# A change to a kernel

A Trainium2 kernel in Tile for eight cores. Each change is traced through the code before it is run; then its result is given, and at the end why.

## The inputs

From the reference program:

~~~python
D_MODEL = 1024
BATCH = 1
SEQ = 256
DEPTH = 2
D_MIX = D_MODEL
GLA_HEADS = 4
GLA_DV = D_MIX // 2 // GLA_HEADS
GLA_DK = GLA_DV // 2
GLA_RANK = 16
GLA_GATE_NORM = 16.0
HG_HEADS = 4
HG_DK = 128
HG_DV = D_MIX // 2 // HG_HEADS
CHUNK = 64
D_FF_DENSE = 2816
N_EXPERTS = 8
TOP_K = 2
D_FF_EXPERT = 3584
PLE_DIM = 256
EPS = 1e-6
HEAD_EPS = 1e-5
F_MIN = 1e-6
GLA_QK = GLA_HEADS * GLA_DK
GLA_V = GLA_HEADS * GLA_DV
HG_K = HG_HEADS * HG_DK
HG_V = HG_HEADS * HG_DV
IN_SPLIT_SIZES = (GLA_QK, GLA_QK, GLA_V, GLA_V, GLA_RANK, GLA_RANK,
                  HG_K, HG_K, HG_K, HG_V, HG_V)
D_IN_PROJ = sum(IN_SPLIT_SIZES)
kernel_name = "hybrid_gla_hgrn2_moe_bidir_encoder"
_drawn_inputs = setup_float32
def setup_float32(seed: int = 0) -> dict:
    key = jax.random.key(0)
    ks = jax.random.split(key, 24)
    f32 = jnp.float32
    def nrm(k, shape, fan_in):
        return jax.random.normal(k, shape, f32) * (fan_in ** -0.5)
    def gain(k, shape):
        return 1.0 + 0.05 * jax.random.normal(k, shape, f32)
    n_dense = (DEPTH + 1) // 2
    n_moe = DEPTH // 2
    return {
        "x": jax.random.normal(ks[0], (BATCH, SEQ, D_MODEL), f32),
        "p": jax.random.normal(ks[1], (DEPTH, BATCH, SEQ, PLE_DIM), f32),
        "w_in": nrm(ks[2], (DEPTH, D_MODEL, D_IN_PROJ), D_MODEL),
        "gla_wg2": nrm(ks[3], (DEPTH, 2, GLA_RANK, GLA_QK), GLA_RANK),
        "gla_bg": 0.1 * jax.random.normal(ks[4], (DEPTH, 2, GLA_QK), f32),
        "hg_lb_logits": jax.random.normal(ks[5], (DEPTH, 2, HG_K), f32),
        "gla_onorm": gain(ks[6], (DEPTH, GLA_DV)),
        "hg_onorm": gain(ks[7], (DEPTH, HG_DV)),
        "w_out": nrm(ks[8], (DEPTH, D_MIX, D_MODEL), D_MIX),
        "norm_mix": gain(ks[9], (DEPTH, D_MODEL)),
        "norm_ffn": gain(ks[10], (DEPTH, D_MODEL)),
        "w_dense_gate": nrm(ks[11], (n_dense, D_MODEL, D_FF_DENSE), D_MODEL),
        "w_dense_up": nrm(ks[12], (n_dense, D_MODEL, D_FF_DENSE), D_MODEL),
        "w_dense_down": nrm(ks[13], (n_dense, D_FF_DENSE, D_MODEL), D_FF_DENSE),
        "w_router": nrm(ks[14], (n_moe, D_MODEL, N_EXPERTS), D_MODEL),
        "w_exp_gate": nrm(ks[15], (n_moe, N_EXPERTS, D_MODEL, D_FF_EXPERT), D_MODEL),
        "w_exp_up": nrm(ks[16], (n_moe, N_EXPERTS, D_MODEL, D_FF_EXPERT), D_MODEL),
        "w_exp_down": nrm(ks[17], (n_moe, N_EXPERTS, D_FF_EXPERT, D_MODEL), D_FF_EXPERT),
        "w_ple_proj": nrm(ks[18], (DEPTH, PLE_DIM, D_MODEL), PLE_DIM),
        "w_ple_gate": nrm(ks[19], (DEPTH, D_MODEL, D_MODEL), D_MODEL),
        "norm_ple": gain(ks[20], (DEPTH, D_MODEL)),
        "norm_final": gain(ks[21], (D_MODEL,)),
    }
def setup_float32(seed=0):
    import zlib
    import numpy as np
    out = dict(_drawn_inputs(seed))
    spreads = {}
    factors = {}
    for name, (base, spread) in spreads.items():
        noise = np.random.default_rng([zlib.crc32(name.encode()), seed]).standard_normal(out[name].shape)
        drawn = base * np.exp(spread * noise) if base else spread * noise
        out[name] = __import__('jax').numpy.asarray(drawn.astype(out[name].dtype))
    for name, factor in factors.items():
        out[name] = (out[name] * factor).astype(out[name].dtype)
    return out
def setup_inputs():
    return {k: jnp.asarray(v).astype(jnp.bfloat16) for k, v in setup_float32(0).items()}
~~~

## The kernel

This version passes the check below. Parts that the changes do not touch are left out, as marked.

~~~python
import numpy as np
import concourse.bass as bass
from concourse import mybir
BF = mybir.dt.bfloat16
F32 = mybir.dt.float32
AF = mybir.ActivationFunctionType
ALU = mybir.AluOpType
EX = ("core_a", "core_b", "hbm")
GROUPS = [list(range(8))]
D = 1024
HALVES = (64, 32, 16, 8, 4)
def input_shard_spec():
    return {
        "w_dense_gate": (None, None, EX),
        "w_dense_up": (None, None, EX),
        "w_dense_down": (None, EX, None),
        "w_exp_gate": (None, EX, None, None),
        "w_exp_up": (None, EX, None, None),
        "w_exp_down": (None, EX, None, None),
    }
def _decay_consts():
    T = 256
    s = np.arange(T)[:, None]
    t = np.arange(T)[None, :]
    def level(h):
        a = (t // (2 * h)) * 2 * h
        up = t >= a + h
        return np.where(up, (s >= a + h) & (s <= t), (s > t) & (s <= a + h - 1)).astype(np.float32)
    def pair(h):
        return ((s // (2 * h) == t // (2 * h)) & (s % (2 * h) < h) & (t % (2 * h) >= h)).astype(np.float32)
    r = (t // 4) * 4 + 1
    diag = ((s > r) & (s <= t)).astype(np.float32) - ((s > t) & (s <= r)).astype(np.float32)
    lv = [level(h) for h in HALVES]
    m = [pair(h) for h in HALVES] + [((s // 4 == t // 4) & (s <= t)).astype(np.float32)]
    cross = level(128)
    out = []
    for d in range(2):
        f = (lambda a: a) if d == 0 else (lambda a: a[::-1, ::-1])
        lo = lambda a: f(a)[:128, :128]
        hi = lambda a: f(a)[128:, 128:]
        cols = [lo(-diag), lo(cross)] + [lo(a) for a in lv] + [lo(diag)]
        cols += [lo(-diag), hi(cross), lo(lv[0]), lo(lv[1])]
        cols += [lo(a) for a in m[:4]]
        for j in range(2):
            cols += [np.full((128, 128), float(j != d), np.float32), lo(m[4]), lo(m[5])]
        on = np.ones((128, 128), np.float32)
        on[:, 0] = d == 0
        on[:, 1] = d == 1
        cols += [on]
        out.append(np.concatenate(cols, axis=1))
    return np.stack(out)
def kernel(tc, ins, outs):
# ... lines 53 to 56 left out
    NPL = 23
    CAP = 96
# ... lines 59 to 61 left out
    iotc = nc.inline_tensor(np.tile(np.arange(256, dtype=np.float32), (128, 1)), name="iota_const")
# ... lines 63 to 73 left out
    ):
        nc.scalar.preload_act_table_set("natural_log_exp_and_others")
        jobs = []
        def dma(out, in_):
            jobs.append((out, in_))
        def issue(n=None, after=None):
            for i in range(len(jobs) if n is None else n):
                o, a = jobs.pop(0)
                d = nc.sync.dma_start(out=o, in_=a)
                if i == 0 and after is not None:
                    tc.add_manual_dep(
                        d.ins, after.ins.name, mybir.DependencyInfo(mybir.DependencyClass.Sync, mybir.DependencyReason.DATA), reason="loads beside the exchange"
                    )
        sdma = nc.scalar.dma_start
        def yone():
            return pp.tile([128, 512], F32, name="y", tag="y", bufs=2)
        def one():
            return pp.tile([128, 512], F32, name="b", tag="b", bufs=6)
        recv_o = [keep.tile([128, 8, 3, 32], BF, name=f"recv_o{l}") for l in range(2)]
        recv_v = [keep.tile([128, 8, 8, 32], BF, name="recv_v")] * 2
        recv_p = [keep.tile([128, 8, 8, 32], BF, name="recv_p")] * 2
        recv_u = keep.tile([128, 8, 8, 32], BF, name="recv_u")
        recv_f = recv_u[:].rearrange("p k r t -> p k (r t)")
        xt = wk.tile([128, 2, 1024], BF, name="xt", tag="t4a")
        nc.sync.dma_start(out=xt[:, 0, :], in_=ins["x"][0, 0:128, :])
        sdma(out=xt[:, 1, :], in_=ins["x"][0, 128:256, :])
        def load_win(l):
            w = wp.tile([128, 8, 784], BF, name="win", tag="win")
            src = ins["w_in"][l].rearrange("(k p) c -> p k c", p=128)
            segs = [
                (0, 16, 1536 + dirn * 16),
                (144, 128, 2080 + head * 128 + dirn * 512),
                (16, 64, 256 + head * 64),
                (80, 64, head * 64),
                (272, 128, 1568 + head * 128),
                (656, 128, 1024 + head * 128 + dirn * 2592),
                (400, 128, 512 + head * 128),
                (528, 128, 3104 + head * 128),
            ]
            g2 = wp.tile([128, 64], BF, name="wg2", tag="wg2")
            for i, (o, n, c) in enumerate(segs):
                dma(out=w[:, :, o : o + n], in_=src[:, :, bass.ds(c, n)])
                if i == 1:
                    dma(out=g2[0:16, :], in_=ins["gla_wg2"][l, bass.ds(dirn, 1), :, bass.ds(head * 64, 64)].rearrange("o r c -> (o r) c"))
                    dma(out=g2[16:17, :], in_=ins["gla_bg"][l, bass.ds(dirn, 1), bass.ds(head * 64, 64)])
            return w, g2
        def load_square(name, l, tag):
            w = wp.tile([128, 8, 1024], BF, name=tag, tag=tag)
            src = ins[name][l].rearrange("(k p) c -> p k c", p=128)
            for i in range(4):
                dma(out=w[:, 2 * i : 2 * i + 2, :], in_=src[:, 2 * i : 2 * i + 2, :])
            return w
        def load_ple(l):
            pj = wp.tile([128, 2, 1024], BF, name="wplp", tag="wplp")
            dma(out=pj[:], in_=ins["w_ple_proj"][l].rearrange("(k p) c -> p k c", p=128))
            return load_square("w_ple_gate", l, "wple"), pj
        idn = keep.tile([128, 128], BF, name="idn")
        sdma(out=idn[:], in_=eye[:, :])
        rows = keep.tile([128, 128], BF, name="rows")
        wide = keep.tile([128, 512], BF, name="wide")
# ... lines 134 to 146 left out
        dc = keep.tile([128, NPL, 128], BF, name="dc")
        dma(out=dc[:], in_=dcon[bass.ds(dirn, 1)].rearrange("o s (a t) -> (o s) a t", t=128))
        xown = wk.tile([32, 1024], BF, name="xown", tag="hid")
        dma(out=xown[:], in_=ins["x"][0, bass.ds(pid * 32, 32), :])
        pown = wk.tile([32, 2, 256], BF, name="pown", tag="st")
        dma(out=pown[:], in_=ins["p"][:, 0, bass.ds(pid * 32, 32), :].rearrange("l t c -> t l c"))
        lbrows = keep.tile([1, 2, 128], BF, name="lbrows")
        lbcols = keep.tile([2, 128], BF, name="lbcols")
        lsrc = ins["hg_lb_logits"][:, bass.ds(dirn, 1), bass.ds(head * 128, 128)]
        dma(out=lbcols[:], in_=lsrc.rearrange("l o c -> (l o) c"))
        dma(out=lbrows[:], in_=lsrc.rearrange("l o c -> o l c"))
        sel = keep.tile([128, 8], F32, name="sel")
        dma(out=sel[:], in_=selc[bass.ds(pid, 1)].rearrange("o p e -> (o p) e"))
        wr = keep.tile([128, 8, 8], BF, name="wr")
        dma(out=wr[:], in_=ins["w_router"][0].rearrange("(k p) e -> p k e", p=128))
        tri = keep.tile([128, 128], BF, name="tri")
        dma(out=tri[:], in_=tric[:, :])
        iot = keep.tile([128, 256], F32, name="iot")
        dma(out=iot[:], in_=iotc[:, :])
        wout0 = load_square("w_out", 0, "wout")
        wdg = wp.tile([128, 8, 352], BF, name="wdg")
        dma(out=wdg[:], in_=ins["w_dense_gate"][0].rearrange("(k p) f -> p k f", p=128))
        wdu = wp.tile([128, 8, 352], BF, name="wdu")
        dma(out=wdu[:], in_=ins["w_dense_up"][0].rearrange("(k p) f -> p k f", p=128))
        wdd = wp.tile([128, 3, 1024], BF, name="wdd")
        dma(out=wdd[:, 0:2, :], in_=ins["w_dense_down"][0, 0:256, :].rearrange("(k p) c -> p k c", p=128))
        dma(out=wdd[0:96, 2, :], in_=ins["w_dense_down"][0, 256:352, :])
        issue()
        ones = keep.tile([128, 128], BF, name="ones")
        nc.vector.memset(ones[:], 1.0)
        onesd = keep.tile([128, 128], BF, name="onesd")
        nc.vector.memset(onesd[:], 1.0 / 1024)
        onesv = keep.tile([128, 128], BF, name="onesv")
        nc.vector.memset(onesv[:], 1.0 / 128)
        epsD = keep.tile([128, 1], F32, name="epsD")
        nc.vector.memset(epsD[:], 1e-6)
        epsH = keep.tile([128, 1], F32, name="epsH")
        nc.vector.memset(epsH[:], 1e-5)
        vecs = keep.tile([128, 128], F32, name="vecs")
        mixw = keep.tile([128, 16], F32, name="mixw")
        def warm(n):
            p = one()
            for i in range(n):
                nc.tensor.matmul(p[:], onesd[:], wide[:], start=True, stop=True)
        nmix = lambda l, k: mixw[:, 8 * l + k : 8 * l + k + 1]
        nffn = lambda l: vecs[:, 16 + 8 * l : 24 + 8 * l]
        nple = lambda l: vecs[:, 32 + 8 * l : 40 + 8 * l]
        nfin = vecs[:, 48:56]
        def rstd_of(ps, eps, dst, scale=1.0):
            nc.scalar.activation(dst, ps, AF.Ln, bias=eps, scale=scale)
            nc.scalar.activation(dst, dst, AF.Exp, scale=-0.5)
        ss = wk.tile([128, 2], F32, name="ss")
        junk = wk.tile([128, 1024], BF, name="junk", tag="t2a")
        junk2 = wk.tile([128, 1024], BF, name="junk2", tag="t4c")
        warm(26)
# ... lines 202 to 205 left out
        rs = wk.tile([128, 2], F32, name="rs")
        rstd_of(ss[:], epsD[:], rs[:], scale=1.0 / 1024)
        nc.vector.tensor_copy(mixw[:], pt[:, 0:16])
        xs = wk.tile([128, 2, 1024], BF, name="xs", tag="t4c")
        for j in range(2):
            nc.vector.tensor_scalar(xs[:, j, :], xt[:, j, :], rs[:, j : j + 1], None, ALU.mult)
        uT = wk.tile([128, 8, 256], BF, name="uT", tag="t4b")
# ... lines 213 to 220 left out
        hres = keep.tile([128, 8, 32], F32, name="hres")
        hf = hres[:].rearrange("p k t -> p (k t)")
        pT = keep.tile([128, 2, 2, 32], BF, name="pT")
        lbc = keep.tile([128, 4], F32, name="lbc")
        lbt = keep.tile([128, 4, 128], F32, name="lbt")
        def own_tokens():
            pt = one()
            for k in range(8):
                nc.tensor.matmul(pt[:, 32 * k : 32 * k + 32], xown[:, 128 * k : 128 * k + 128], idn[0:32, 0:32], start=True, stop=True)
            nc.vector.tensor_copy(hf, pt[:, 0:256])
            pt = one()
            for l in range(2):
                for k in range(2):
                    c = 32 * (2 * l + k)
                    nc.tensor.matmul(pt[:, c : c + 32], pown[:, l, 128 * k : 128 * k + 128], idn[0:32, 0:32], start=True, stop=True)
            nc.scalar.copy(pT[:].rearrange("p a b t -> p (a b t)"), pt[:, 0:128])
        def lower_bounds():
            pt = one()
            nc.tensor.matmul(pt[:, 0:2], lbcols[:], idn[0:2, 0:2], start=True, stop=True)
            nc.vector.tensor_copy(lbc[:, 2:4], pt[:, 0:2])
            nc.vector.tensor_tensor(lbc[:, 0:1], lbc[:, 2:3], lbc[:, 3:4], ALU.subtract)
            nc.vector.tensor_scalar(lbc[:, 0:1], lbc[:, 0:1], 40.0, -40.0, ALU.min, ALU.max)
            nc.scalar.activation(lbc[:, 1:2], lbc[:, 0:1], AF.Exp)
            nc.vector.tensor_scalar(lbc[:, 2:3], lbc[:, 1:2], 1.0, None, ALU.add)
            nc.vector.reciprocal(lbc[:, 2:3], lbc[:, 2:3])
            nc.vector.tensor_tensor(lbc[:, 3:4], lbc[:, 1:2], lbc[:, 2:3], ALU.mult)
            pt = one()
            nc.tensor.matmul(pt[:, 0:256], ones[0:1, :], lbrows[:].rearrange("p a b -> p (a b)"), start=True, stop=True)
            nc.vector.tensor_copy(lbt[:, 0:2, :].rearrange("p a b -> p (a b)"), pt[:, 0:256])
            nc.vector.tensor_tensor(lbt[:, 0, :], lbt[:, 0, :], lbt[:, 1, :], ALU.subtract)
            nc.vector.tensor_scalar(lbt[:, 0, :], lbt[:, 0, :], 40.0, -40.0, ALU.min, ALU.max)
            nc.scalar.activation(lbt[:, 1, :], lbt[:, 0, :], AF.Exp)
            nc.vector.tensor_scalar(lbt[:, 2, :], lbt[:, 1, :], 1.0, None, ALU.add)
            nc.vector.reciprocal(lbt[:, 2, :], lbt[:, 2, :])
            nc.vector.tensor_tensor(lbt[:, 3, :], lbt[:, 1, :], lbt[:, 2, :], ALU.mult)
        def local_norm(wvec, dst):
            sq = wk2.tile([128, 8, 32], BF, name="sq")
            nc.vector.tensor_tensor(sq[:], hres[:], hres[:], ALU.mult)
            p = one()
            for k in range(8):
                nc.tensor.matmul(p[:, 0:32], onesd[:], sq[:, k, :], start=k == 0, stop=k == 7)
            rr = wk2.tile([128, 32], F32, name="rr")
            rstd_of(p[:, 0:32], epsD[:], rr[:])
            hw = wk2.tile([128, 8, 32], F32, name="hw")
            nc.gpsimd.tensor_tensor(hw[:], hres[:], wvec.unsqueeze(2).to_broadcast([128, 8, 32]), ALU.mult)
            return nc.vector.tensor_tensor(dst, hw[:], rr[:].unsqueeze(1).to_broadcast([128, 8, 32]), ALU.mult)
        def mixer(l, u, win, g2, wout):
            mm = nc.tensor.matmul
            as3 = lambda a: a.rearrange("p (s t) -> p s t", t=32)
            send = wk2.tile([128, 8, 3, 32], BF, name="send")
# ... lines 271 to 277 left out
            glr = wk2.tile([32, 256], BF, name="glr")
# ... lines 279 to 289 left out
            gm = wk2.tile([128, 3, 128], F32, name="gm")
# ... lines 291 to 294 left out
            gg = wk2.tile([128, 2, 64], BF, name="gg")
            nc.vector.tensor_tensor(gg[:].rearrange("p a b -> p (a b)"), gm[:, 0, :], gm[:, 2, :], ALU.subtract)
            zz = [wk.tile([128, 1024], F32, name=n, tag=n) for n in ("z", "e", "sg")]
            z, e, sg = zz
            gh = wk2.tile([128, 2, 128], BF, name="gh")
# ... lines 300 to 306 left out
            else:
                nc.scalar.activation(sg[:, t4], sg[:, t4], AF.Exp, scale=-1.0)
                s3 = sg[:, t4].rearrange("p (a b) -> p a b", a=2)
                nc.vector.tensor_tensor(s3, s3, lbt[:, 3:4, :].to_broadcast([128, 2, 128]), ALU.mult)
                nc.vector.tensor_tensor(s3, s3, lbt[:, 2:3, :].to_broadcast([128, 2, 128]), ALU.add)
                nc.vector.tensor_scalar(sg[:, t4], sg[:, t4], 1e-6, None, ALU.max)
                nc.scalar.activation(ghf, sg[:, t4], AF.Ln)
            gkq = wk2.tile([128, 3, 128], BF, name="gkq")
            nc.vector.tensor_copy(gkq[:, 0:2, :].rearrange("p a b -> p (a b)"), pk[:, 0:256])
            nc.scalar.activation(gkq[:, 2, :], pk[:, 256:384], AF.Copy, scale=0.125)
            pf = one()
            for o, c0 in ((0, 144), (256, 272)):
                for k in range(8):
                    mm(pf[:, o : o + 256], win[:, k, c0 : c0 + 128], u(k), start=k == 0, stop=k == 7)
            hq = wk2.tile([128, 256], BF, name="hq")
            hk = wk2.tile([128, 256], BF, name="hk")
# ... lines 323 to 330 left out
            def exps(pes, lw, j, n, pos):
                mm(pes[0], lw, dc[:, 0:4, :] if j == 0 else dc[:, 8:12, :], start=True, stop=True, **pos)
                mm(pes[1], lw, dc[:, 4:8, :], start=True, stop=True, **pos)
            pe = [yone(), yone()]
            for j in range(2):
                exps([p[64 * j : 64 * j + 64, :] for p in pe], gg[:, j, :], j, 64, dict(tile_position=(0, 64 * j)))
            for j in range(2):
                mm(pk[64 * j : 64 * j + 64, 384:512], gg[:, 1 - j, :], dc[:, 9 if j == 0 else 1, :], start=True, stop=True, tile_position=(0, 64 * j))
            ee = wk2.tile([128, 8, 128], BF, name="ee", bufs=3)
            for i in range(2):
                nc.scalar.activation(ee[:, 4 * i : 4 * i + 4, :].rearrange("p a b -> p (a b)"), pe[i][:], AF.Exp, scale=1.0 / 16)
            ex = wk2.tile([128, 128], BF, name="ex")
            nc.scalar.activation(ex[:], pk[:, 384:512], AF.Exp, scale=1.0 / 16)
            ehg = []
            for j in range(2):
                pe = [yone(), yone()] if j else [one(), one()]
                exps([p[:] for p in pe], gh[:, j, :], j, 128, {})
                eh = wk2.tile([128, 8, 128], BF, name="ee", bufs=3)
# ... lines 349 to 351 left out
            qt = wk2.tile([128, 1, 7, 128], BF, name="qt")
            kt = wk2.tile([128, 1, 7, 128], BF, name="kt")
            kx = wk2.tile([128, 128], BF, name="kx")
            b7 = [128, 7, 128]
            nc.vector.tensor_tensor(qt[:, 0], ee[:, 1:8, :], gkq[:, 2:3, :].to_broadcast(b7), ALU.mult)
            nc.vector.tensor_tensor(kt[:, 0], ee[:, 0:7, :], gkq[:, 0:1, :].to_broadcast(b7), ALU.mult)
            nc.gpsimd.tensor_tensor(kx[:], ex[:], gkq[:, 1, :], ALU.mult)
            pv = one()
            for j in range(2):
                for k in range(8):
                    mm(pv[:, 256 * j : 256 * j + 256], u(k, j), win[:, k, 400:656], start=k == 0, stop=k == 7)
            vv = wk2.tile([128, 2, 256], BF, name="vv")
            nc.scalar.copy(vv[:].rearrange("p a b -> p (a b)"), pv[:])
            pr = one()
            for k in range(8):
                mm(pr[:, 0:256], win[:, k, 656:784], u(k), start=k == 0, stop=k == 7)
            qt2 = wk2.tile([128, 2, 7, 128], BF, name="qt2")
            kt2 = wk2.tile([128, 2, 7, 128], BF, name="kt2")
            def planes(j):
                sl = slice(128 * j, 128 * j + 128)
                nc.vector.tensor_tensor(qt2[:, j], ehg[j][:, 1:8, :], hq[:, sl].unsqueeze(1).to_broadcast(b7), ALU.mult)
                nc.vector.tensor_tensor(kt2[:, j], ehg[j][:, 0:7, :], hk[:, sl].unsqueeze(1).to_broadcast(b7), ALU.mult)
            pl = [(2, 1), (3, 2), (4, 3), (5, 4), (6, 5), (0, 6)]
            def scores(kx_, kk, qq, sm, j):
                p1 = one()
                p2 = one()
                mm(p2[:, 0:128], kx_, qq(0), start=True, stop=True)
                for i in range(2):
                    mm(p2[:, 128 + 128 * i : 256 + 128 * i], kk(pl[4 + i][0]), qq(pl[4 + i][1]), start=True, stop=True)
                for i in range(4):
                    mm(p1[:, 128 * i : 128 * i + 128], kk(pl[i][0]), qq(pl[i][1]), start=True, stop=True)
                raw = wk2.tile([128, 3, 128], BF, name="raw", bufs=2)
                nc.scalar.copy(raw[:].rearrange("p a b -> p (a b)"), p2[:, 0:384])
                nc.gpsimd.tensor_tensor(sm[:, j, 4:7, :], raw[:], dc[:, 16 + 3 * j : 19 + 3 * j, :], ALU.mult)
                nc.vector.tensor_tensor(sm[:, j, 0:4, :], p1[:].rearrange("p (a b) -> p a b", b=128), dc[:, 12:16, :], ALU.mult)
                return p2
            def attend(kind, p2, sm, j):
                vo = 128 * kind
                o = p2[:, 384:512]
                for i in range(7):
                    mm(o, vv[:, 1 - j if i == 4 else j, vo : vo + 128], sm[:, j, i, :], start=i == 0, stop=i == 6)
                return nc.scalar.copy(send[:, 4 * j : 4 * j + 4, kind, :], as3(o))
            sm = [wk2.tile([128, 2, 7, 128], BF, name=f"sm{i}", tag=f"sm{i}") for i in range(2)]
# ... lines 395 to 397 left out
            pg = [sg0(0), sg0(1)]
            planes(0)
            planes(1)
            nc.vector.tensor_scalar(z[:, t1], pr[:, 0:256], -44.0, None, ALU.max)
# ... lines 402 to 404 left out
            if l == 0:
                head_gains()
# ... lines 407 to 419 left out
            o = wk2.tile([128, 4, 2, 32], F32, name="osum")
            arrived["o%d" % l] = nc.vector.tensor_tensor(o[:], rv[:, :, 0, 0:2, :], rv[:, :, 1, 0:2, :], ALU.add)
            osq = wk2.tile([128, 256], BF, name="osq")
# ... lines 423 to 426 left out
            rr = wk2.tile([128, 256], F32, name="rr2")
# ... lines 428 to 430 left out
            y = wk2.tile([128, 4, 2, 32], BF, name="y")
# ... lines 432 to 437 left out
        def ple(l, w, pj):
            u3 = wk2.tile([128, 8, 32], BF, name="u3")
            pr = one()
            mm = nc.tensor.matmul
            for m in range(8):
                for c in range(2):
                    mm(pr[:, 32 * m : 32 * m + 32], pj[:, c, 128 * m : 128 * m + 128], pT[:, l, c, :], start=c == 0, stop=c == 1)
            prs = wk2.tile([128, 256], F32, name="prs", tag="osum")
            nc.scalar.activation(prs[:], pr[:, 0:256], AF.Copy, scale=0.5)
            local_norm(nple(l), u3[:])
            nc.scalar.preload_act_table_set("silu_and_others")
            pg = one()
            for m in range(8):
                for c in range(8):
                    mm(pg[:, 32 * m : 32 * m + 32], w[:, c, 128 * m : 128 * m + 128], u3[:, c, :], start=c == 0, stop=c == 7)
            gz = wk2.tile([128, 256], F32, name="gz")
            nc.scalar.activation(gz[:], pg[:, 0:256], AF.Tanh, scale=0.5)
            nc.scalar.preload_act_table_set("natural_log_exp_and_others")
            nc.vector.scalar_tensor_tensor(gz[:], gz[:], 1.0, prs[:], ALU.add, ALU.mult)
            nc.vector.tensor_tensor(hf, hf, gz[:], ALU.add)
        arrived = {}
        def gather(dst, src, name, pat="R p f -> S p R f", between=None):
            cc.remote_dma_broadcast_einops(dst, src, remote_sem=sem[name], repeat=pat)
            if between:
                between()
            cc.wait_inc(sem[name], 16, acquire=[dst])
        def glu(dst, pg, n, parts):
            eg = wk2.tile([128, 256], F32, name="eg", bufs=2)
            P = slice(0, parts)
            nc.scalar.activation(eg[P, 0:n], pg[P, 0, :], AF.Silu)
            return nc.vector.tensor_tensor(dst, eg[P, 0:n], pg[P, 1, :], ALU.mult)
        def fold_partials(l, part, between=None):
            cc.remote_dma_broadcast_einops(recv_p[l][:].rearrange("p r a b -> p r (a b)"), part, remote_sem=sem["p%d" % l], rearrange="R p S f -> S p R f")
            if between:
                between()
            cc.wait_inc(sem["p%d" % l], 16, acquire=[recv_p[l][:]])
            p = one()
            for r in range(8):
                arrived["p%d" % l] = nc.tensor.matmul(p[:, 0:256], idn[:], recv_p[l][:, r].rearrange("p a b -> p (a b)"), start=r == 0, stop=r == 7)
            nc.vector.tensor_tensor(hf, hf, p[:, 0:256], ALU.add)
        wrow = [keep.tile([128, 1], F32, name=f"wrow{l}") for l in range(2)]
        fwdcol = keep.tile([128, 1], F32, name="fwdcol")[:]
        bwdcol = keep.tile([128, 1], F32, name="bwdcol")[:]
        def head_gains():
            pt = one()
            nc.tensor.matmul(pt[:, 0:128], rows[:], idn[:], start=True, stop=True)
            nc.vector.tensor_copy(vecs[:], pt[:, 0:128])
            nc.vector.tensor_copy(fwdcol, dc[:, 22, 0:1])
            nc.vector.tensor_copy(bwdcol, dc[:, 22, 1:2])
            for l in range(2):
                nc.vector.tensor_tensor(wrow[l][:], vecs[:, 56 + l : 57 + l], fwdcol, ALU.mult)
                nc.vector.scalar_tensor_tensor(wrow[l][:], vecs[:, 58 + l : 59 + l], bwdcol, wrow[l][:], ALU.mult, ALU.add)
        names = ["o0", "v0", "p0", "u", "o1", "v1", "p1", "f"]
        shared = [recv_o[0][:], recv_o[1][:], recv_v[0][:], recv_p[0][:], recv_u[:]]
        with tc.manual_schedule(engines={mybir.EngineType.SP, mybir.EngineType.Activation}), tc.collective(replica_groups=GROUPS, shared_outs=shared, sems=8) as cc:
# ... lines 493 to 499 left out
            def load_unit(fp, tag=None):
                if tag == "dense":
                    t = [wp.tile([128, 2048], BF, name="u" + x, tag=x)[:] for x in ("wdg", "wdu", "wdd")]
                elif tag:
                    whole = wp.tile([128, 3, 2048], BF, name="unit", tag=tag)
                    t = [whole[:, i, :] for i in range(3)]
                else:
                    t = [ep.tile([128, 2048], BF, name="ue", tag=x)[:] for x in ("ug", "uu", "ud")]
                eg_ = t[0].rearrange("p (k c) -> p k c", c=256)
                eu_ = t[1].rearrange("p (k c) -> p k c", c=256)
                ed_ = t[2].rearrange("p (k c) -> p k c", c=1024)
                dma(out=eg_, in_=wge[:, :, 256 * fp : 256 * fp + 256])
                dma(out=eu_, in_=wue[:, :, 256 * fp : 256 * fp + 256])
                dma(out=ed_, in_=wde[:, 2 * fp : 2 * fp + 2, :])
                return eg_, eu_, ed_
            def after_send(l, sent):
                if l == 0:
                    ple0.extend(load_ple(0))
                    issue(4, sent)
                    own_tokens()
                else:
                    units.extend([load_unit(4, "wple"), load_unit(5, "win")])
                    issue(4, sent)
# ... lines 523 to 525 left out
            v = wk2.tile([128, 8, 32], BF, name="v")
# ... lines 527 to 529 left out
            def beside_v0():
                issue(None, vi)
                warm(8)
            gather(rall(recv_v[0]), flat(v[:]), "v0", between=beside_v0)
            hid = wk.tile([128, 3, 256], BF, name="hid", tag="hid")
# ... lines 535 to 541 left out
            part = wk.tile([128, 8, 8, 32], BF, name="part", tag="t4c")
# ... lines 543 to 558 left out
            def beside_p0():
                issue(6, pi)
                warm(9)
                lower_bounds()
            fold_partials(0, rall(part), beside_p0)
            ple(0, *ple0)
            u1 = wk2.tile([128, 8, 32], BF, name="u1")
            ui = local_norm(vecs[:, 8:16], u1[:])
            units.extend([load_unit(1), load_unit(2), load_unit(3, "dense")])
            def beside_u():
                issue(None, ui)
                warm(8)
            gather(recv_u[:], u1[:], "u", "R p k t -> S p k R t", between=beside_u)
            mixer(1, lambda k, j=None: flat2(recv_u[:, k]) if j is None else flat2(recv_u[:, k])[:, 128 * j : 128 * j + 128], *win1, wout1)
            v = wk2.tile([128, 8, 32], BF, name="v")
# ... lines 574 to 577 left out
            def beside_v1():
                issue(None, vi)
                warm(8)
# ... lines 581 to 586 left out
            ple1 = load_ple(1)
            units.append(load_unit(13))
            late = jobs[3:5]
            del jobs[3:5]
            jobs.extend(late)
            issue()
            lg = wk.tile([128, 2, 8], F32, name="lg")
            nc.vector.tensor_copy(lg[:].rearrange("p a b -> p (a b)"), prt[:, 0:16])
            vtok = wk.tile([128, 2, 1024], BF, name="vtok", tag="t4a")
# ... lines 596 to 601 left out
            mx = wk.tile([128, 2, 8], F32, name="mx")
            sc = wk.tile([128, 5, 2], F32, name="sc")
            ex = wk.tile([128, 2, 2, 8], F32, name="ex")
# ... lines 605 to 615 left out
            mbf = wk.tile([128, 2], BF, name="mbf")
# ... lines 617 to 623 left out
            pos = wk.tile([128, 4], F32, name="pos")
            nc.vector.tensor_copy(pos[:, 0:3], ppos[:, 0:3])
            cnt = wk.tile([128, 1], mybir.dt.int32, name="cnt")
# ... lines 627 to 633 left out
            part = wk.tile([128, 8, 8, 32], BF, name="part", tag="t4c")
            def expert_pass(i0, n, get_unit):
                mm = nc.tensor.matmul
                st = wk.tile([128, 2, n], BF, name="st", tag="st")
                sgt = wk.tile([128, 2, n], BF, name="sgt", tag="sgt")
                for j in range(2):
                    nc.vector.tensor_scalar(st[:, j, :], iot[:, i0 : i0 + n], pos[:, j : j + 1], mown[:, j : j + 1], ALU.is_equal, ALU.mult)
                vg = wk.tile([128, 8, n], BF, name="vg", tag="t2a")
# ... lines 642 to 652 left out
                gt = wk.tile([128, 256], BF, name="gt")
                nc.scalar.copy(gt[0:n, :], pg[0:n, 0:256])
                hes = [wk2.tile([128, 2, 128], BF, name=f"he{i}", tag=f"he{i}") for i in range(2)]
# ... lines 656 to 658 left out
                yp = [yone(), yone()]
                def down(fp, he, ed_):
                    for f in range(2):
                        for q in range(2):
                            mm(yp[q][:], he[:, f, :], ed_[:, f, 512 * q : 512 * q + 512], start=fp == 0 and f == 0, stop=fp == 13 and f == 1)
                late = None
                for fp in range(14):
                    eg_, eu_, ed_ = get_unit(fp)
                    pgu = one()[:, 0 : 4 * n].rearrange("p (a b) -> p a b", a=2)
# ... lines 668 to 672 left out
                    eg = wk2.tile([128, 256], F32, name="eg", bufs=2)
# ... lines 674 to 679 left out
                ys = wk.tile([128, 1024], BF, name="ys", tag="t4b")
# ... lines 681 to 695 left out
            def reload(fp):
                u = load_unit(fp)
                issue()
                return u
            expert_pass(0, CAP, lambda fp: units[fp])
            many = nc.values_load(cnt[0:1, 0:1], min_val=0, max_val=256)
# ... lines 702 to 705 left out
            fold_partials(1, rall(part), lambda: warm(9))
            ple(1, *ple1)
            fin = wk2.tile([128, 8, 32], BF, name="fin")
# ... lines 709 to 713 left out
            fo = wk2.tile([128, 256], BF, name="fo")
# ... lines 715 to 719 left out
~~~

## The check

Each version is built for the chip and then run in the instruction-level simulator with its race detector on. The run must end, and the outputs must be finite and agree with the reference within bounds. A version can fail by a data race, a semaphore race, a deadlock, NaN or inf, wrong values, a read of memory that it has not written, or a refusal by the build. The simulator fills memory that was never written with NaN and refuses most reads of bytes that still belong to an earlier tile. Tile gives a tile its slot at its first write; tiles of one tag take their slots in the order in which the code first writes them, while other ready work may be reordered; a deadlock over slots is found when the kernel is built.

## Change 1, to the kernel above

~~~diff
--- before.py
+++ after.py
@@ -38,11 +38,8 @@
         f = (lambda a: a) if d == 0 else (lambda a: a[::-1, ::-1])
         lo = lambda a: f(a)[:128, :128]
         hi = lambda a: f(a)[128:, 128:]
-        cols = [lo(-diag), lo(cross)] + [lo(a) for a in lv] + [lo(diag)]
-        cols += [lo(-diag), hi(cross), lo(lv[0]), lo(lv[1])]
-        cols += [lo(a) for a in m[:4]]
-        for j in range(2):
-            cols += [np.full((128, 128), float(j != d), np.float32), lo(m[4]), lo(m[5])]
+        cols = [hi(cross), lo(-diag), lo(cross)] + [lo(a) for a in lv] + [lo(diag)]
+        cols += [lo(a) for a in m]
         on = np.ones((128, 128), np.float32)
         on[:, 0] = d == 0
         on[:, 1] = d == 1
@@ -54,7 +51,7 @@
     nc = tc.nc
     out = outs[0]
     bf = ml_dtypes.bfloat16
-    NPL = 23
+    NPL = 16
     CAP = 96
     dcon = nc.inline_tensor(_decay_consts().astype(bf), name="decay_consts")
     eye = nc.inline_tensor(np.eye(128, dtype=np.float32).astype(bf), name="eye_const")
@@ -76,14 +73,21 @@
         jobs = []
         def dma(out, in_):
             jobs.append((out, in_))
-        def issue(n=None, after=None):
-            for i in range(len(jobs) if n is None else n):
+        def cost(ap):
+            n = 1
+            for d in ap.shape:
+                n *= d
+            return n * 2 / 330e3 * (2 if ap.shape[-1] * 2 < 512 else 1)
+        def issue(budget=1e9, after=None):
+            while jobs and budget > 0.4:
                 o, a = jobs.pop(0)
+                budget -= cost(o)
                 d = nc.sync.dma_start(out=o, in_=a)
-                if i == 0 and after is not None:
+                if after is not None:
                     tc.add_manual_dep(
                         d.ins, after.ins.name, mybir.DependencyInfo(mybir.DependencyClass.Sync, mybir.DependencyReason.DATA), reason="loads beside the exchange"
                     )
+                    after = None
         sdma = nc.scalar.dma_start
         def yone():
             return pp.tile([128, 512], F32, name="y", tag="y", bufs=2)
@@ -120,8 +124,8 @@
         def load_square(name, l, tag):
             w = wp.tile([128, 8, 1024], BF, name=tag, tag=tag)
             src = ins[name][l].rearrange("(k p) c -> p k c", p=128)
-            for i in range(4):
-                dma(out=w[:, 2 * i : 2 * i + 2, :], in_=src[:, 2 * i : 2 * i + 2, :])
+            for i in range(8):
+                dma(out=w[:, i, :], in_=src[:, i, :])
             return w
         def load_ple(l):
             pj = wp.tile([128, 2, 1024], BF, name="wplp", tag="wplp")
@@ -198,7 +202,7 @@
         ss = wk.tile([128, 2], F32, name="ss")
         junk = wk.tile([128, 1024], BF, name="junk", tag="t2a")
         junk2 = wk.tile([128, 1024], BF, name="junk2", tag="t4c")
-        warm(26)
+        warm(13)
         pt = one()
         nc.tensor.matmul(pt[:, 0:16], rows[0:16, :], idn[0:16, 0:16], start=True, stop=True)
         nc.scalar.activation(junk[:], xt[:, 0, :], AF.Square, accum_out=ss[:, 0:1])
@@ -306,6 +310,7 @@
                 nc.vector.tensor_scalar(ghf, sg[:, t4], -1.0, float(np.log(1e-6)), ALU.mult, ALU.max)
             else:
                 nc.scalar.activation(sg[:, t4], sg[:, t4], AF.Exp, scale=-1.0)
+            def forget_tail():
                 s3 = sg[:, t4].rearrange("p (a b) -> p a b", a=2)
                 nc.vector.tensor_tensor(s3, s3, lbt[:, 3:4, :].to_broadcast([128, 2, 128]), ALU.mult)
                 nc.vector.tensor_tensor(s3, s3, lbt[:, 2:3, :].to_broadcast([128, 2, 128]), ALU.add)
@@ -314,10 +319,37 @@
             gkq = wk2.tile([128, 3, 128], BF, name="gkq")
             nc.vector.tensor_copy(gkq[:, 0:2, :].rearrange("p a b -> p (a b)"), pk[:, 0:256])
             nc.scalar.activation(gkq[:, 2, :], pk[:, 256:384], AF.Copy, scale=0.125)
+            def exps(pes, lw, j, pos):
+                if j == 0:
+                    mm(pes[0], lw, dc[:, 1:5, :], start=True, stop=True, **pos)
+                else:
+                    mm(pes[0][:, 0:128], lw, dc[:, 1, :], start=True, stop=True, **pos)
+                    mm(pes[0][:, 128:256], lw, dc[:, 0, :], start=True, stop=True, **pos)
+                    mm(pes[0][:, 256:512], lw, dc[:, 3:5, :], start=True, stop=True, **pos)
+                mm(pes[1], lw, dc[:, 5:9, :], start=True, stop=True, **pos)
+            pe = [yone(), yone()]
+            for j in range(2):
+                exps([p[64 * j : 64 * j + 64, :] for p in pe], gg[:, j, :], j, dict(tile_position=(0, 64 * j)))
+            for j in range(2):
+                mm(pk[64 * j : 64 * j + 64, 384:512], gg[:, 1 - j, :], dc[:, 0 if j == 0 else 2, :], start=True, stop=True, tile_position=(0, 64 * j))
+            ee = wk2.tile([128, 8, 128], BF, name="ee", bufs=3)
+            for i in range(2):
+                nc.scalar.activation(ee[:, 4 * i : 4 * i + 4, :].rearrange("p a b -> p (a b)"), pe[i][:], AF.Exp, scale=1.0 / 16)
+            ex = wk2.tile([128, 128], BF, name="ex")
+            nc.scalar.activation(ex[:], pk[:, 384:512], AF.Exp, scale=1.0 / 16)
+            qt = wk2.tile([128, 1, 7, 128], BF, name="qt")
+            kt = wk2.tile([128, 1, 7, 128], BF, name="kt")
+            kx = wk2.tile([128, 128], BF, name="kx")
+            b7 = [128, 7, 128]
+            nc.vector.tensor_tensor(qt[:, 0], ee[:, 1:8, :], gkq[:, 2:3, :].to_broadcast(b7), ALU.mult)
+            nc.vector.tensor_tensor(kt[:, 0], ee[:, 0:7, :], gkq[:, 0:1, :].to_broadcast(b7), ALU.mult)
+            nc.gpsimd.tensor_tensor(kx[:], ex[:], gkq[:, 1, :], ALU.mult)
             pf = one()
             for o, c0 in ((0, 144), (256, 272)):
                 for k in range(8):
                     mm(pf[:, o : o + 256], win[:, k, c0 : c0 + 128], u(k), start=k == 0, stop=k == 7)
+            if l:
+                forget_tail()
             hq = wk2.tile([128, 256], BF, name="hq")
             hk = wk2.tile([128, 256], BF, name="hk")
             t2 = slice(0, 512)
@@ -328,43 +360,14 @@
             omlb = 1.0 if l == 0 else lbc[:, 3:4]
             nc.vector.scalar_tensor_tensor(hk[:], e[:, 0:256], omlb, sg[:, 0:256], ALU.mult, ALU.mult)
             nc.vector.scalar_tensor_tensor(hq[:], z[:, 256:512], 128.0**-0.5, sg[:, 256:512], ALU.mult, ALU.mult)
-            def exps(pes, lw, j, n, pos):
-                mm(pes[0], lw, dc[:, 0:4, :] if j == 0 else dc[:, 8:12, :], start=True, stop=True, **pos)
-                mm(pes[1], lw, dc[:, 4:8, :], start=True, stop=True, **pos)
-            pe = [yone(), yone()]
-            for j in range(2):
-                exps([p[64 * j : 64 * j + 64, :] for p in pe], gg[:, j, :], j, 64, dict(tile_position=(0, 64 * j)))
-            for j in range(2):
-                mm(pk[64 * j : 64 * j + 64, 384:512], gg[:, 1 - j, :], dc[:, 9 if j == 0 else 1, :], start=True, stop=True, tile_position=(0, 64 * j))
-            ee = wk2.tile([128, 8, 128], BF, name="ee", bufs=3)
-            for i in range(2):
-                nc.scalar.activation(ee[:, 4 * i : 4 * i + 4, :].rearrange("p a b -> p (a b)"), pe[i][:], AF.Exp, scale=1.0 / 16)
-            ex = wk2.tile([128, 128], BF, name="ex")
-            nc.scalar.activation(ex[:], pk[:, 384:512], AF.Exp, scale=1.0 / 16)
             ehg = []
             for j in range(2):
                 pe = [yone(), yone()] if j else [one(), one()]
-                exps([p[:] for p in pe], gh[:, j, :], j, 128, {})
+                exps([p[:] for p in pe], gh[:, j, :], j, {})
                 eh = wk2.tile([128, 8, 128], BF, name="ee", bufs=3)
                 for i in range(2):
                     nc.scalar.activation(eh[:, 4 * i : 4 * i + 4, :].rearrange("p a b -> p (a b)"), pe[i][:], AF.Exp)
                 ehg.append(eh)
-            qt = wk2.tile([128, 1, 7, 128], BF, name="qt")
-            kt = wk2.tile([128, 1, 7, 128], BF, name="kt")
-            kx = wk2.tile([128, 128], BF, name="kx")
-            b7 = [128, 7, 128]
-            nc.vector.tensor_tensor(qt[:, 0], ee[:, 1:8, :], gkq[:, 2:3, :].to_broadcast(b7), ALU.mult)
-            nc.vector.tensor_tensor(kt[:, 0], ee[:, 0:7, :], gkq[:, 0:1, :].to_broadcast(b7), ALU.mult)
-            nc.gpsimd.tensor_tensor(kx[:], ex[:], gkq[:, 1, :], ALU.mult)
-            pv = one()
-            for j in range(2):
-                for k in range(8):
-                    mm(pv[:, 256 * j : 256 * j + 256], u(k, j), win[:, k, 400:656], start=k == 0, stop=k == 7)
-            vv = wk2.tile([128, 2, 256], BF, name="vv")
-            nc.scalar.copy(vv[:].rearrange("p a b -> p (a b)"), pv[:])
-            pr = one()
-            for k in range(8):
-                mm(pr[:, 0:256], win[:, k, 656:784], u(k), start=k == 0, stop=k == 7)
             qt2 = wk2.tile([128, 2, 7, 128], BF, name="qt2")
             kt2 = wk2.tile([128, 2, 7, 128], BF, name="kt2")
             def planes(j):
@@ -380,10 +383,11 @@
                     mm(p2[:, 128 + 128 * i : 256 + 128 * i], kk(pl[4 + i][0]), qq(pl[4 + i][1]), start=True, stop=True)
                 for i in range(4):
                     mm(p1[:, 128 * i : 128 * i + 128], kk(pl[i][0]), qq(pl[i][1]), start=True, stop=True)
-                raw = wk2.tile([128, 3, 128], BF, name="raw", bufs=2)
-                nc.scalar.copy(raw[:].rearrange("p a b -> p (a b)"), p2[:, 0:384])
-                nc.gpsimd.tensor_tensor(sm[:, j, 4:7, :], raw[:], dc[:, 16 + 3 * j : 19 + 3 * j, :], ALU.mult)
-                nc.vector.tensor_tensor(sm[:, j, 0:4, :], p1[:].rearrange("p (a b) -> p a b", b=128), dc[:, 12:16, :], ALU.mult)
+                raw = wk2.tile([128, 2, 128], BF, name="raw", bufs=2)
+                nc.scalar.copy(raw[:].rearrange("p a b -> p (a b)"), p2[:, 128:384])
+                nc.gpsimd.tensor_tensor(sm[:, j, 5:7, :], raw[:], dc[:, 13:15, :], ALU.mult)
+                nc.scalar.activation(sm[:, j, 4, :], p2[:, 0:128], AF.Copy, scale=fwdcol if j else bwdcol)
+                nc.vector.tensor_tensor(sm[:, j, 0:4, :], p1[:].rearrange("p (a b) -> p a b", b=128), dc[:, 9:13, :], ALU.mult)
                 return p2
             def attend(kind, p2, sm, j):
                 vo = 128 * kind
@@ -395,15 +399,24 @@
             sg0 = lambda j: scores(kx[64 * j : 64 * j + 64, :], lambda i: kt[64 * j : 64 * j + 64, 0, i, :], lambda i: qt[64 * j : 64 * j + 64, 0, i, :], sm[0], j)
             sh0 = lambda j: scores(kt2[:, 1 - j, 1, :], lambda i: kt2[:, j, i, :], lambda i: qt2[:, j, i, :], sm[1], j)
             t1 = slice(512, 768)
+            if l == 0:
+                head_gains()
             pg = [sg0(0), sg0(1)]
             planes(0)
             planes(1)
+            pv = one()
+            for j in range(2):
+                for k in range(8):
+                    mm(pv[:, 256 * j : 256 * j + 256], u(k, j), win[:, k, 400:656], start=k == 0, stop=k == 7)
+            vv = wk2.tile([128, 2, 256], BF, name="vv")
+            nc.scalar.copy(vv[:].rearrange("p a b -> p (a b)"), pv[:])
+            pr = one()
+            for k in range(8):
+                mm(pr[:, 0:256], win[:, k, 656:784], u(k), start=k == 0, stop=k == 7)
             nc.vector.tensor_scalar(z[:, t1], pr[:, 0:256], -44.0, None, ALU.max)
             nc.scalar.activation(e[:, t1], z[:, t1], AF.Exp, scale=-1.0)
             nc.scalar.activation(sg[:, t1], e[:, t1], AF.Ln, bias=1.0)
             nc.scalar.activation(sg[:, t1], sg[:, t1], AF.Exp, scale=-1.0)
-            if l == 0:
-                head_gains()
             ph0 = sh0(0)
             attend(0, pg[0], sm[0], 0)
             attend(0, pg[1], sm[0], 1)
@@ -435,23 +448,36 @@
                 for c in range(8):
                     mm(pm[:, 32 * m : 32 * m + 32], wout[:, c, 128 * m : 128 * m + 128], y[:, c % 4, c // 4, :], start=c == 0, stop=c == 7)
             nc.vector.tensor_tensor(hf, hf, pm[:, 0:256], ALU.add)
-        def ple(l, w, pj):
-            u3 = wk2.tile([128, 8, 32], BF, name="u3")
+        def ple_proj(l, pj):
             pr = one()
-            mm = nc.tensor.matmul
             for m in range(8):
                 for c in range(2):
-                    mm(pr[:, 32 * m : 32 * m + 32], pj[:, c, 128 * m : 128 * m + 128], pT[:, l, c, :], start=c == 0, stop=c == 1)
+                    nc.tensor.matmul(pr[:, 32 * m : 32 * m + 32], pj[:, c, 128 * m : 128 * m + 128], pT[:, l, c, :], start=c == 0, stop=c == 1)
             prs = wk2.tile([128, 256], F32, name="prs", tag="osum")
             nc.scalar.activation(prs[:], pr[:, 0:256], AF.Copy, scale=0.5)
-            local_norm(nple(l), u3[:])
-            nc.scalar.preload_act_table_set("silu_and_others")
+            return prs
+        def ple(l, w, prs):
+            mm = nc.tensor.matmul
+            u3 = wk2.tile([128, 8, 32], BF, name="u3")
+            nc.vector.tensor_tensor(u3[:], hres[:], nple(l).unsqueeze(2).to_broadcast([128, 8, 32]), ALU.mult)
+            sq = wk2.tile([128, 8, 32], BF, name="sq")
+            nc.scalar.activation(sq[:], hres[:], AF.Square)
+            ps = one()
             pg = one()
+            rr = wk2.tile([128, 32], F32, name="rr")
             for m in range(8):
                 for c in range(8):
                     mm(pg[:, 32 * m : 32 * m + 32], w[:, c, 128 * m : 128 * m + 128], u3[:, c, :], start=c == 0, stop=c == 7)
+                if m == 2:
+                    for k in range(8):
+                        mm(ps[:, 0:32], onesd[:], sq[:, k, :], start=k == 0, stop=k == 7)
+            rstd_of(ps[:, 0:32], epsD[:], rr[:])
+            nc.scalar.preload_act_table_set("silu_and_others")
             gz = wk2.tile([128, 256], F32, name="gz")
-            nc.scalar.activation(gz[:], pg[:, 0:256], AF.Tanh, scale=0.5)
+            nc.vector.tensor_tensor(
+                gz[:].rearrange("p (m t) -> p m t", t=32), pg[:, 0:256].rearrange("p (m t) -> p m t", t=32), rr[:].unsqueeze(1).to_broadcast([128, 8, 32]), ALU.mult
+            )
+            nc.scalar.activation(gz[:], gz[:], AF.Tanh, scale=0.5)
             nc.scalar.preload_act_table_set("natural_log_exp_and_others")
             nc.vector.scalar_tensor_tensor(gz[:], gz[:], 1.0, prs[:], ALU.add, ALU.mult)
             nc.vector.tensor_tensor(hf, hf, gz[:], ALU.add)
@@ -482,8 +508,8 @@
             pt = one()
             nc.tensor.matmul(pt[:, 0:128], rows[:], idn[:], start=True, stop=True)
             nc.vector.tensor_copy(vecs[:], pt[:, 0:128])
-            nc.vector.tensor_copy(fwdcol, dc[:, 22, 0:1])
-            nc.vector.tensor_copy(bwdcol, dc[:, 22, 1:2])
+            nc.vector.tensor_copy(fwdcol, dc[:, 15, 0:1])
+            nc.vector.tensor_copy(bwdcol, dc[:, 15, 1:2])
             for l in range(2):
                 nc.vector.tensor_tensor(wrow[l][:], vecs[:, 56 + l : 57 + l], fwdcol, ALU.mult)
                 nc.vector.scalar_tensor_tensor(wrow[l][:], vecs[:, 58 + l : 59 + l], bwdcol, wrow[l][:], ALU.mult, ALU.add)
@@ -508,18 +534,20 @@
                 eg_ = t[0].rearrange("p (k c) -> p k c", c=256)
                 eu_ = t[1].rearrange("p (k c) -> p k c", c=256)
                 ed_ = t[2].rearrange("p (k c) -> p k c", c=1024)
-                dma(out=eg_, in_=wge[:, :, 256 * fp : 256 * fp + 256])
-                dma(out=eu_, in_=wue[:, :, 256 * fp : 256 * fp + 256])
-                dma(out=ed_, in_=wde[:, 2 * fp : 2 * fp + 2, :])
+                for t_, w_ in ((eg_, wge), (eu_, wue)):
+                    for h in range(2):
+                        dma(out=t_[:, 4 * h : 4 * h + 4, :], in_=w_[:, 4 * h : 4 * h + 4, 256 * fp : 256 * fp + 256])
+                for h in range(2):
+                    dma(out=ed_[:, h, :], in_=wde[:, 2 * fp + h, :])
                 return eg_, eu_, ed_
             def after_send(l, sent):
                 if l == 0:
                     ple0.extend(load_ple(0))
-                    issue(4, sent)
+                    issue(7.9, sent)
                     own_tokens()
                 else:
-                    units.extend([load_unit(4, "wple"), load_unit(5, "win")])
-                    issue(4, sent)
+                    units.append(load_unit(5, "win"))
+                    issue(7.4, sent)
             ple0 = []
             units = []
             mixer(0, lambda k, j=None: uT[:, k, :] if j is None else uT[:, k, 128 * j : 128 * j + 128], *win0, wout0)
@@ -528,8 +556,9 @@
             nc.scalar.preload_act_table_set("silu_and_others")
             win1 = load_win(1)
             def beside_v0():
-                issue(None, vi)
+                issue(11.2, vi)
                 warm(8)
+                lower_bounds()
             gather(rall(recv_v[0]), flat(v[:]), "v0", between=beside_v0)
             hid = wk.tile([128, 3, 256], BF, name="hid", tag="hid")
             for f in range(3):
@@ -557,16 +586,17 @@
             wout1 = load_square("w_out", 1, "wout")
             units.append(load_unit(0))
             def beside_p0():
-                issue(6, pi)
-                warm(9)
-                lower_bounds()
+                issue(9.6, pi)
+                prs.append(ple_proj(0, ple0[1]))
+                warm(5)
+            prs = []
             fold_partials(0, rall(part), beside_p0)
-            ple(0, *ple0)
+            ple(0, ple0[0], prs[0])
             u1 = wk2.tile([128, 8, 32], BF, name="u1")
             ui = local_norm(vecs[:, 8:16], u1[:])
-            units.extend([load_unit(1), load_unit(2), load_unit(3, "dense")])
+            units.extend([load_unit(1), load_unit(2), load_unit(3, "dense"), load_unit(4, "wple")])
             def beside_u():
-                issue(None, ui)
+                issue(16.5, ui)
                 warm(8)
             gather(recv_u[:], u1[:], "u", "R p k t -> S p k R t", between=beside_u)
             mixer(1, lambda k, j=None: flat2(recv_u[:, k]) if j is None else flat2(recv_u[:, k])[:, 128 * j : 128 * j + 128], *win1, wout1)
@@ -576,7 +606,7 @@
             for fp in range(7, 13):
                 units.append(load_unit(fp, {10: "dense", 11: "win", 12: "wout"}.get(fp)))
             def beside_v1():
-                issue(None, vi)
+                issue(after=vi)
                 warm(8)
             gather(recv_v[1][:], v[:], "v1", "R p k t -> S p k R t", between=beside_v1)
             vT = lambda k, j: flat2(recv_v[1][:, k])[:, 128 * j : 128 * j + 128]
@@ -584,12 +614,9 @@
             for j in range(2):
                 for k in range(8):
                     nc.tensor.matmul(prt[:, 8 * j : 8 * j + 8], vT(k, j), wr[:, k, :], start=k == 0, stop=k == 7)
+            units.append(load_unit(13))
             ple1 = load_ple(1)
-            units.append(load_unit(13))
-            late = jobs[3:5]
-            del jobs[3:5]
-            jobs.extend(late)
-            issue()
+            issue(4.77 + 7)
             lg = wk.tile([128, 2, 8], F32, name="lg")
             nc.vector.tensor_copy(lg[:].rearrange("p a b -> p (a b)"), prt[:, 0:16])
             vtok = wk.tile([128, 2, 1024], BF, name="vtok", tag="t4a")
@@ -664,6 +691,10 @@
                 late = None
                 for fp in range(14):
                     eg_, eu_, ed_ = get_unit(fp)
+                    if i0 == 0 and fp == 13:
+                        down(*late)
+                        late = None
+                        warm(16)
                     pgu = one()[:, 0 : 4 * n].rearrange("p (a b) -> p a b", a=2)
                     for i, w in enumerate((eg_, eu_)):
                         for f in range(2):
@@ -697,14 +728,18 @@
                 u = load_unit(fp)
                 issue()
                 return u
+            many = nc.values_load(cnt[0:1, 0:1], min_val=0, max_val=256)
             expert_pass(0, CAP, lambda fp: units[fp])
-            many = nc.values_load(cnt[0:1, 0:1], min_val=0, max_val=256)
             with tc.If(many > CAP):
                 expert_pass(CAP, 128, reload)
                 expert_pass(CAP + 128, 128 - CAP, reload)
             nc.scalar.preload_act_table_set("natural_log_exp_and_others")
-            fold_partials(1, rall(part), lambda: warm(9))
-            ple(1, *ple1)
+            prs = []
+            def beside_p1():
+                issue()
+                prs.append(ple_proj(1, ple1[1]))
+            fold_partials(1, rall(part), beside_p1)
+            ple(1, ple1[0], prs[0])
             fin = wk2.tile([128, 8, 32], BF, name="fin")
             local_norm(nfin, fin[:])
             pf = one()
~~~

### Trace

1. Hunks in order.
 - `_decay_consts`/`NPL`: the planes of `dc` go from 23 to 16.
 - `issue`: takes a budget in place of a count, and may leave jobs in `jobs`.
 - `load_square`: eight pieces instead of four. `warm(26)` becomes 13.
 - `mixer`: `forget_tail` split off; `exps`, `ee`, `ex`, `qt`, `kt`, `kx` moved up; `pv`, `pr` moved down; `raw` shrinks to two planes; plane 4 of `sm` becomes a ScalarE copy scaled by `fwdcol`/`bwdcol`; `head_gains` moved earlier.
 - `ple`: split into `ple_proj` and `ple`, with the norm factor applied after the gate matmul.
 - `load_unit`: six pieces. Unit 4 (tag `wple`) is queued in the `u` phase.
 - Budgets in `after_send` and the `beside_*` functions. `lower_bounds` moved to `beside_v0`.
 - Unit 13 now precedes `load_ple(1)`, followed by `issue(4.77 + 7)`.
 - `expert_pass`: early `down(*late)` and `warm(16)` at fp 13. `many` is read before the pass. `beside_p1` calls `issue()`.

2. Planes. New order: 0 hi(cross), 1 -diag, 2 lo(cross), 3..7 levels, 8 diag, 9..14 the six masks, 15 `on`; that is 16. For j=0, `dc[:, 1:5]` is -diag, cross, lv0, lv1 and `5:9` is lv2, lv3, lv4, diag, matching old 0:4 and 4:8. For j=1, planes 1, 0, 3:5 match old 8:12. The `pk` planes 9 and 1 become 0 and 2. Masks 9:13 and 13:15 match old 12:16 and m4, m5. Every index maps.

3. Does the scaled copy keep the old mask? Old plane 16+3j was `float(j != d)`: for j=0 it is one when d=1, which is `on[:, 1]`, `bwdcol`; for j=1 it is one when d=0, `fwdcol`. `scale=fwdcol if j else bwdcol` agrees. `head_gains()` now stands before `sg0(0)`, so both columns are written before their first read. A [128,1] scale operand is legal on ScalarE.

4. Three `start=True` matmuls now share the bank of `pes[0]` for j=1. Each clears the bank's bits, but the Trainium skill's PSUM page says only bits are cleared, not data. Nothing accumulates across them and their columns 0:128, 128:256, 256:512 are disjoint, so the data stands.

5. PSUM tag `b`, six slots: do the late `pv` and `pr` starve? Held then: `p2` from `sg0(0)` and from `sg0(1)`, plus `pv` and `pr`; four. The `p1` tiles release once masked and `pf` once gated. `attend` needs `vv`, whose copy comes from `pv` before it. No cycle.

6. `forget_tail` runs only for l=1 and reads `lbt`, written by `lower_bounds` in `beside_v0`, before mixer 1. `hk` reads `lbc[:, 3:4]` from the same call. `prs` (tag `osum`) is written after mixer 0's `osum` is done and read in `ple` before mixer 1. In `ple`, `ps` and `pg` are separate banks, and `rr` scales columns (token axis), so it commutes with the channel contraction. Sound.

7. Budgets. A 1024-element bf16 piece costs 131072·2/330000 = 0.794; `pj` costs 1.589.
 - `after_send(0)`: 7.9 − 1.589 = 6.311; after seven squares 0.75, above 0.4, so the eighth goes. Empty.
 - `beside_v0`: win1 totals about 9.74 with the short-row factor, under 11.2. Empty.
 - `beside_p0`: 14 pieces against 9.6; after twelve 0.07. Two remain (unit 0's down half).
 - `beside_u`: 2 + 24 pieces against 16.5; after twenty 0.61, so 21 go. Five of unit 4 remain.
 - `after_send(1)`: 5 + 6 against 7.4; nine go, two remain.
 - `beside_v1`: `issue(after=vi)` has budget 1e9 and empties the list.
 All these pieces are issued unconditionally before the expert pass.

8. The last budget: `issue(4.77 + 7)` = 11.77. Unit 13: six pieces, 4.766, leaving 7.004. `pj`: 5.415. Squares: 4.621, 3.826, 3.032, 2.237, 1.443, 0.649; 0.649 > 0.4 so a seventh goes, leaving −0.146. The loop stops. One job remains: `w[:, 7, :]` of layer 1's `w_ple_gate` in the `wple` tile. Who issues it?

9. Code that follows: `expert_pass(0, CAP, lambda fp: units[fp])`, whose getter issues nothing. Part of `expert_pass` is left out; the printed parts contain no `issue`. Then
 `with tc.If(many > CAP): expert_pass(CAP, 128, reload)`.
 Python traces the body whatever the runtime value. `reload(0)` does `load_unit(0)`, which appends six jobs behind the leftover, and `issue()`, which pops everything from the front: the square piece 7 first. So that DMA is emitted inside the conditional. By `beside_p1`, `issue()` finds `jobs` empty.

10. Is the branch taken everywhere? `many` is this core's expert count, one expert per core. Top-2 of 256 tokens gives 512 assignments; all eight cores above 96 would need at least 776. At least three cores must skip the branch. On these, `w[:, 7, :]` is never written at runtime, though the build sees a traced write.

11. What do those bytes hold? The `wple` slot was layer 0's square (16384 bytes per partition), then unit 4, `[128, 3, 2048]`, 12288 bytes, then layer 1's square. Piece 7 is bytes 14336 to 16383, beyond unit 4, so it still holds layer 0's data from an earlier tile. `ple(1, ple1[0], prs[0])` reads `w[:, c, ...]` for c=7 in all eight `m`. That is a read of bytes never written for this tile. The old code issued all jobs with `issue()` before the pass, so none could slip into the branch.

12. Remaining: could SP stall on the slot? Unit 13 now sits ahead of the `wple` writes, which wait for unit 4's reads in the pass; unit 4 needs none of them, so no cycle shows. `down(*late)` at fp 13 is followed by `late = None`; the handling of `late` is partly left out. `many` read earlier only needs `cnt`.

13. Weighing: the planes, scales and budgets up to `v1` hold. The leftover piece caught by `reload` inside `tc.If` is certain by count on at least three cores. The simulator should refuse the first gate matmul in `ple(1)` with c=7, since those bytes belong to an earlier tile; if they were allowed, the result would be wrong values instead. The forecast is a read of memory not written for this tile.

Verdict before the run: it reads memory that it has not written, or goes out of bounds (chance of passing: 6 in 100).

### Result

The version read memory that it had not written, or went out of bounds.

~~~text
concourse.bass_interp.WorkerFailure: Worker process crashed during simulation: 1 (exit code 1), 2 (exit code 1), 3 (exit code 1), 4 (exit code 1), 5 (exit code 1), 6 (exit code 1), 8 (exit code 1)
Worker 1 raised RuntimeError: Attempt to read data for sbuf tensor wple_1526 (id: 173) accessed memory that's potentially conflicting with
- wple_569 (line 125, id: 79)
(The other workers' errors are in this exception's `raised`, and on stderr.)
~~~

## Trying a fix

Steps 8 to 11 found it. `wple_1526` is layer 1's `w_ple_gate` tile and `wple_569` likely layer 0's, whose bytes remain where `w[:, 7, :]` was queued but emitted only inside `tc.If(many > CAP)`. A repair must empty `jobs` unconditionally before that `If`.

~~~diff
--- before.py
+++ after.py
@@ -731,4 +731,5 @@
             many = nc.values_load(cnt[0:1, 0:1], min_val=0, max_val=256)
             expert_pass(0, CAP, lambda fp: units[fp])
+            issue()
             with tc.If(many > CAP):
                 expert_pass(CAP, 128, reload)
~~~

The one leftover piece is now emitted on every core after the first expert pass, so all eight pieces of the gate tile are written before `ple(1, ...)`, and `reload` pops only its own unit. It adds no tile; its slot waits only for unit 4, whose reads stand earlier in the pass. `beside_p1` then finds an empty list. The remaining risk is a fault in the exchange or the final layer that the crash hid, which looks small. Chance of passing: 88 in 100.

The patched version passed the check.

The passing run confirms that the leftover piece was the only fault the check saw; the patched version was not run on a chip. The patch cures the fault, since every core now issues the piece before the `If`. It gives up what the `issue()` in `beside_p1` was placed for, loading that piece beside the `p1` exchange, and leaves that call with nothing to issue. Emptying `jobs` before the `If` is not the only repair, as the text before the run has it: holding the leftover out of `jobs` while the arm is traced, so that `beside_p1` issues it on every core, would by the code do as well. No second place to mend shows in the printed code.

## Why change 1 failed

The rule, from the code: Python traces the arm of `tc.If(many > CAP)` on every build, but its DMAs run only where the arm is taken, so a load needed on every path must be issued on every path, not in that arm alone. Before the change, `issue()` without a budget emptied `jobs` ahead of the expert pass, so `reload` found only its own unit there. By the code a chip is harmed too: a core that skips the arm would contract rows 896 to 1023 with layer 0's weights. Not run.

The trace in hindsight. Steps 8 to 11 decided it, and the cause is the one reported. Their budget arithmetic and byte ranges hold when recounted.

Step 9 rested on the printed parts of `expert_pass`, and step 10 took `many` to be this core's expert count from partly unprinted lines. Its bound, 8 × 97 = 776 against 512, shows by itself only that one core skips; 6 × 97 = 582 is also above 512, so at most five cores take the arm and at least three skip, as the step says. Seven workers crashed, and nothing shows what the remaining one did. The patched version settles the doubts of steps 5 and 12 about slots for the simulator: the repair leaves those lines alone.

To carry over. When a queue of pending loads gains a budget that can leave jobs behind, follow each leftover to the place that issues it, and check that no load that every core needs is issued only inside an arm that some cores skip.
